# A change to a kernel

A Trainium2 kernel in raw Bass. Each change is traced through the code before it is run; then its result is given, and at the end why.

## The inputs

From the reference program:

~~~python
D_MODEL = 1024
BATCH = 1
SEQ = 1024
DEPTH = 1
DEC_BATCH = 8
DEC_SEQ = 1
PAST_LEN = 256
PAGE_SIZE = 128
RET_HEADS = 4
RET_DK = 128
RET_DV = 256
RET_CHUNK = 128
RET_QK = RET_HEADS * RET_DK
RET_V = RET_HEADS * RET_DV
ATT_GROUPS = ((128, 1), (512, 4), (2048, 16))
N_GROUPS = 3
HEADS_PER_GROUP = 4
ATT_HEADS = N_GROUPS * HEADS_PER_GROUP
HEAD_DIM = 64
ATT_BLOCK = 128
ATT_W = ATT_HEADS * HEAD_DIM
ATT_OUT = HEADS_PER_GROUP * HEAD_DIM
D_FF = -(-8 * D_MODEL // (3 * 256)) * 256
COL_SIZES = (RET_QK, RET_QK, RET_V, RET_V, ATT_W, ATT_W, ATT_W, D_MODEL, D_MODEL)
D_IN = 2 * RET_QK + 2 * RET_V + 3 * ATT_W + 2 * D_MODEL
RMS_EPS = 1e-6
GN_EPS = 1e-5
kernel_name = 'retention_dilated_attn_hybrid_step'
_drawn_inputs = setup_inputs
def setup_inputs(seed: int = 0) -> dict:
    key = jax.random.key(seed)
    ks = jax.random.split(key, 16)
    f32 = jnp.float32
    nrm = jax.random.normal
    wl = [min(w, PAST_LEN) for (w, _) in ATT_GROUPS]
    return {
        'x_prompt': nrm(ks[0], (BATCH, SEQ, D_MODEL), f32),
        'x_sample': nrm(ks[1], (DEC_BATCH, DEC_SEQ, D_MODEL), f32),
        'state_ret': nrm(ks[2], (DEPTH, DEC_BATCH, RET_HEADS, RET_DK, RET_DV), f32),
        'cache_kv_w128': nrm(ks[3], (DEPTH, DEC_BATCH, wl[0], 2, HEADS_PER_GROUP, HEAD_DIM), f32),
        'cache_kv_w512': nrm(ks[4], (DEPTH, DEC_BATCH, wl[1], 2, HEADS_PER_GROUP, HEAD_DIM), f32),
        'cache_kv_w2048': nrm(ks[5], (DEPTH, DEC_BATCH, wl[2], 2, HEADS_PER_GROUP, HEAD_DIM), f32),
        'norm_mix': 1.0 + 0.01 * nrm(ks[6], (DEPTH, D_MODEL), f32),
        'w_in': nrm(ks[7], (DEPTH, D_MODEL, D_IN), f32) * D_MODEL ** -0.5,
        'w_ret_branch': nrm(ks[8], (DEPTH, RET_V, D_MODEL), f32) * RET_V ** -0.5,
        'w_att_branch': nrm(ks[9], (DEPTH, ATT_OUT, D_MODEL), f32) * ATT_OUT ** -0.5,
        'w_out': nrm(ks[10], (DEPTH, D_MODEL, D_MODEL), f32) * D_MODEL ** -0.5,
        'norm_ffn': 1.0 + 0.01 * nrm(ks[11], (DEPTH, D_MODEL), f32),
        'w_gate_up': nrm(ks[12], (DEPTH, D_MODEL, 2 * D_FF), f32) * D_MODEL ** -0.5,
        'w_down': nrm(ks[13], (DEPTH, D_FF, D_MODEL), f32) * D_FF ** -0.5,
        'norm_final': 1.0 + 0.01 * nrm(ks[14], (D_MODEL,), f32),
    }
def setup_inputs(seed=0):
    import zlib
    import numpy as np
    out = dict(_drawn_inputs(seed))
    spreads = {}
    factors = {'norm_mix': 3.446, 'norm_ffn': 7.862, 'norm_final': 5.747}
    for name, (base, spread) in spreads.items():
        noise = np.random.default_rng([zlib.crc32(name.encode()), seed]).standard_normal(out[name].shape)
        drawn = base * np.exp(spread * noise) if base else spread * noise
        out[name] = __import__('jax').numpy.asarray(drawn.astype(out[name].dtype))
    for name, factor in factors.items():
        out[name] = (out[name] * factor).astype(out[name].dtype)
    return out
~~~

## The kernel

This version passes the check below. Parts that the changes do not touch are left out, as marked.

~~~python
from contextlib import ExitStack
import numpy as np
import concourse.bass as bass
from concourse import mybir
F32 = mybir.dt.float32
F32R = mybir.dt.float32r
ALU = mybir.AluOpType
ACT = mybir.ActivationFunctionType
AX_X = mybir.AxisListType.X
ds = bass.ds
P = 128
D = 1024
SEQ = 1024
SAMPLES = 8
TOKENS = SEQ + SAMPLES
PIECES = 3
PIECE = TOKENS // PIECES
KT = D // P
HEADS, DK, DV = 4, 128, 256
# ... lines 20 to 23 left out
AH, HD = 4, 64
PAST = (128, 256, 256)
D_FF = 2816
# ... lines 27 to 34 left out
S_ROWS = 64 + SAMPLES
# ... lines 36 to 45 left out
U_OUT = U_ATT + 8
U_DOWN = U_OUT + 8
FF_CHUNKS = (8, 7, 7)
U_FINAL = U_DOWN + 8 * len(FF_CHUNKS)
HALF, QUAD, KH = TOKENS // 2, TOKENS // 4, KT // 2
PAIRS_FF = D_FF // (2 * P)
PRODUCTS, SNAPS, COMBOS = 7, 4, 4
# ... lines 53 to 67 left out
T_MERGE = T_SAMPLE + 10
T_NORM2 = T_MERGE + 4
T_END = T_NORM2 + 4
VT, VS, KT_, KS, SC, UP, OUT_, OUTER, OS, TURN, TS = 0, 4, 5, 7, 8, 10, 14, 18, 22, 23, 27
# ... lines 72 to 78 stand in the diff
X_NORM = ((0, 1, 2), (3, 4, 5), (6, 7), (8,))
LATE_AT = ((0, 1), (0, 2), (0, 4), (0, 5), (0, 6), (0, 7), (3, 5), (4, 0), (4, 3), (4, 4), (7, 1), (7, 2), (7, 3), (7, 4))
ATT_SLOT = 4
POOL_LOW = 6
K_STORES = ((0, 0, 0, 0), (0, 1, 0, 0), (1, 2, 0, 0), (2, 3, 1, 1))
CONSTS = {}
_at = 0
for _name, _n in (("ident", P), ("ones", P), ("eye8", 64), ("tail", HEADS), ("gamma_c", HEADS),
# ... lines 87 to 90 left out
def tables():
# ... lines 92 to 110 left out
    for n in range(SAMPLES):
        for h in range(AH):
            row = n * AH + h
# ... lines 114 to 118 left out
    for name, (at, n) in CONSTS.items():
# ... lines 120 to 130 left out
class Place:
    def __init__(self, first, per=0, turn=None):
        assert first % 2 == 0 and per % 2 == 0
        self.first, self.per, self.turn = first, per, turn
    def n(self, j):
        at = self.first + j
        return at if self.turn is None else self.turn * self.per + at
    def half(self, j):
        at = (self.first + j) // 2
        return at if self.turn is None else self.turn * (self.per // 2) + at
class Steps:
# ... lines 142 to 146 left out
    def settle(self):
        self.eng.wait_ge(self.sem, self.count if self.shift is None else self.shift + self.count)
# ... lines 149 to 151 left out
    def leave(self, turns):
        count, self.shift, per = self.saved
        assert self.count - count == per, (self.count - count, per)
        self.count = count + per * turns
def wait(eng, sem, value):
    if not isinstance(value, int) or value > 0:
        eng.wait_ge(sem, value)
def build(nc, a, out):
    ctx = ExitStack()
    with ctx:
        def sb(name, shape, dt=F32, stack=ctx):
            return stack.enter_context(nc.sbuf_tensor(name, shape, dt))
        def scratch(name, shape):
            return nc.dram_tensor(name, shape, F32, kind="Internal").ap()
        def sem(name):
            return ctx.enter_context(nc.semaphore(name))
        a_hi = sb("a_hi", [P, KT, TOKENS], F32R)
        with ExitStack() as s:
            gate_a = sb("gate_a", [P, 2, TOKENS], stack=s)
        a_lo = sb("a_lo", [P, KT, TOKENS], F32R)
        with ExitStack() as s:
            wide = sb("wide", [P, KT, TOKENS], stack=s)
        s_lo = sb("s_lo", [P, KT, TOKENS], F32R)
        with ExitStack() as s:
            w_raw = sb("w_raw", [P, 2, KT, P], stack=s)
            w_part = sb("w_part", [P, 2, 2, KT, P], F32R, stack=s)
# ... lines 178 to 182 left out
        def const(name, rows=P):
            at, n = CONSTS[name]
            return consts[0:rows, at:at + n]
# ... lines 186 to 190 left out
        with ExitStack() as s:
            stage = sb("stage", [P, 2, TOKENS], stack=s)
            with ExitStack() as r:
                decay = sb("decay", [P, HEADS, P], stack=r)
                inner = sb("inner", [P, HEADS, P], stack=r)
                q_t = sb("q_t", [P, TOKENS], stack=r)
# ... lines 197 to 207 left out
                s_kparts = sb("s_kparts", [S_ROWS, SAMPLES, DK], F32R, stack=r)
                s_vparts = sb("s_vparts", [S_ROWS, DV], F32R, stack=r)
                s_ktok = sb("s_ktok", [SAMPLES, DK], stack=r)
                s_khigh = sb("s_khigh", [SAMPLES, DK], F32R, stack=r)
                s_klow = sb("s_klow", [SAMPLES, DK], stack=r)
                s_vtok = sb("s_vtok", [SAMPLES, DV], stack=r)
                s_qmask = sb("s_qmask", [P, SAMPLES, SAMPLES], stack=r)
# ... lines 215 to 252 left out
        with ExitStack() as s:
            temp = sb("temp", [P, 2, TOKENS], stack=s)
            s2_hi = sb("s2_hi", [P, KH, HALF], F32R, stack=s)
            with ExitStack() as r:
                s4_hi = sb("s4_hi", [P, KH, HALF], F32R, stack=r)
# ... lines 258 to 260 left out
                snap = sb("snap", [P, SNAPS, HALF], stack=r)
                h_out = sb("h_out", [P, 2, TOKENS], stack=r)
# ... lines 263 to 267 left out
        with ExitStack() as s:
            unit_ps = [s.enter_context(nc.psum_tensor(f"unit_ps{g}", [P, PIECES, 512], F32)) for g in range(2)]
# ... lines 270 to 297 left out
        w_split = sem("w_split")
        unit_done = sem("unit_done")
        unit_free = [sem(f"unit_free{g}") for g in range(2)]
        task_done = [sem(f"task_done{b}") for b in range(2)]
        task_free = [sem(f"task_free{b}") for b in range(2)]
        a_ready = sem("a_ready")
# ... lines 304 to 308 left out
        masked_ready = sem("masked_ready")
# ... lines 310 to 336 left out
        s_raw = sem("s_raw")
        s_high = sem("s_high")
        s_ready = sem("s_ready")
# ... lines 340 to 343 left out
        product_done = sem("product_done")
        snap_done = sem("snap_done")
        combined = sem("combined")
# ... lines 347 to 349 left out
        h_stored = sem("h_stored")
        h_loaded = [sem(f"h_loaded{k}") for k in range(KT)]
        h_high = sem("h_high")
        h_ready = sem("h_ready")
# ... lines 354 to 370 left out
        first, second = slice(0, HALF), slice(HALF, TOKENS)
        def moving(s, k):
            return ((a_hi[:, k, first], a_lo[:, k, first]),
                    (a_hi[:, KH + k, first], a_lo[:, KH + k, first]),
                    (s2_hi[:, k, :], s_lo[:, k, first]),
                    (a_hi[:, k, second], s_lo[:, KH + k, second]),
                    (a_lo[:, k, second], s_lo[:, k, second]),
                    (a_hi[:, KH + k, second], a_lo[:, KH + k, second]),
                    (s4_hi[:, k, :], s_lo[:, KH + k, first]))[s]
        def part_slot(s):
            return slots_a[:, s] if s < 4 else slots_b[:, s - 4]
        def source(s, raw):
# ... lines 383 to 388 stand in the diff
            if g == 0:
                return ap[:, ds(t * P, tokens)]
            if g == 1:
                start = (t // 4) * 512 + t % 4 if isinstance(t, int) else t
# ... lines 393 to 396 left out
        def _(sp):
            def load(pl, j, kt, src):
                wait(sp, w_split, pl.n(j) - 1)
                sp.dma_start(w_raw[:, j % 2, 0:kt, :], src).then_inc(w_loaded[j % 2], 16)
# ... lines 401 to 414 left out
            for b in range(2):
                sp.wait_ge(task_free[b], CHUNKS + 1)
            sp.dma_start(x_spill.rearrange("k p t -> p k t"), wide[:]).then_inc(x_spilled, 16)
            for b in range(2):
                sp.wait_ge(task_free[b], T_RET // 2)
# ... lines 420 to 457 left out
            for s in range(2):
                sp.wait_ge(w_split, U_ATT - 1 + s)
                for m in range(ATT_SLOT * s, ATT_SLOT * (s + 1)):
                    at = 2 * (m % ATT_SLOT)
                    sp.dma_start(w_raw[:, s, at:at + 2, :], w_att[:, :, m * P:(m + 1) * P]).then_inc(w_loaded[s], 16)
            sp.wait_ge(w_split, U_ATT + ATT_SLOT)
            sp.dma_start(w_raw[:, 0], w_out[:, :, 0:P]).then_inc(w_loaded[0], 16)
            sp.wait_ge(spilled[1], 16 * 17)
            sp.wait_ge(unit_done, U_ATT)
# ... lines 467 to 478 left out
            sp.wait_ge(unit_done, U_OUT)
            x_load(0)
            for m in range(KT):
                if m + 2 < KT:
                    load(Place(U_OUT), m + 2, KT, w_out[:, :, (m + 2) * P:(m + 3) * P])
                elif m + 2 == KT:
                    sp.wait_ge(w_split, U_DOWN)
                    pair_load(0, raw_a, 0)
                sp.wait_ge(unit_free[m % 2], Place(U_OUT).half(m) + 1)
# ... lines 488 to 493 left out
            sp.wait_ge(unit_done, U_DOWN)
            pair_load(1, raw_b, 0)
            def h_store(t):
                sp.wait_ge(h_done, t * 2 + 2)
                sp.dma_start(h_spill[ds(t * 2, 2)].rearrange("f p t -> p f t"), h_out[:]).then_inc(h_stored, 16)
# ... lines 499 to 507 stand in the diff
            def row_load(c, k):
                wait(sp, h_loaded[k], 16 * c)
                sp.dma_start(h_rows(c)[1][:, k, :].bitcast(F32), h_spill[sum(FF_CHUNKS[:c]) + k]).then_inc(h_loaded[k], 16)
            last = PRODUCTS * (2 * PAIRS_FF - 1)
# ... lines 512 to 514 left out
            sp.wait_ge(h_stored, 16 * (PAIRS_FF - 1))
            sp.wait_ge(product_done, last + 5)
            for k in range(KH):
                row_load(0, k)
# ... lines 519 to 525 stand in the diff
            sp.wait_ge(x2_stored, 16 * KT)
# ... lines 527 to 532 stand in the diff
                row_load(1, k)
                if k + 4 < KT:
                    down_load(0, k + 4)
            for m in range(2):
                down_load(1, m)
            sp.wait_ge(unit_done, U_DOWN + 8)
            for k in range(FF_CHUNKS[2]):
# ... lines 540 to 544 left out
            sp.wait_ge(unit_done, U_FINAL)
# ... lines 546 to 561 left out
        def _(pool):
            def split(pl, j, kt, replaced=None):
                s = j % 2
                pool.wait_ge(w_loaded[s], pl.half(j) * 16 + 16)
                wait(pool, unit_done, pl.n(j) - 1 if replaced is None else replaced)
                raw, part = w_raw[:, s, 0:kt, :], w_part[:, s, :, 0:kt, :]
                one = const("ones").unsqueeze(1).to_broadcast([P, kt, P])
                pool.tensor_tensor(part[:, 0], raw, one, ALU.mult).then_inc(w_high, 1)
# ... lines 570 to 577 left out
            for s in range(2):
# ... lines 579 to 581 left out
                raw, part = w_raw[:, s], w_part[:, s]
# ... lines 583 to 601 left out
            def pair_weights(t, x, raw, begun=None):
                b11, b12 = raw[:, 0:KH, 0:P], raw[:, 0:KH, P:2 * P]
                b21, b22 = raw[:, KH:KT, 0:P], raw[:, KH:KT, P:2 * P]
# ... lines 605 to 631 left out
            for c, nf in enumerate(FF_CHUNKS):
                at = 2 if c == 0 else 0
# ... lines 634 to 637 left out
        def _(pe):
            ident = const("ident")
            def unit(pl, j, kt, hi, lo, ready=None, between=None, at=None):
                s = j % 2
                slot, k0, weights = at or (s, 0, pl.n(j) + 1)
                pe.wait_ge(w_split, weights)
                wait(pe, unit_free[s], pl.half(j))
                for k in range(kt):
                    if between:
                        between(k)
                    if ready:
                        pe.wait_ge(ready[0], ready[1] + k + 1)
                    for part, (w, x) in enumerate(((0, hi), (0, lo), (1, hi))):
                        for n in range(PIECES):
                            mm = pe.matmul(unit_ps[s][:, n, 0:PIECE], w_part[:, slot, w, k0 + k, :],
                                           x[:, k, n * PIECE:(n + 1) * PIECE],
                                           start=(k == 0 and part == 0), stop=(k == kt - 1 and part == 2))
                mm.then_inc(unit_done, 1)
                if between:
                    between(kt)
# ... lines 658 to 750 left out
            def ret_stage(pl, up, heads):
                for j in range(6):
                    unit(up, j, KT, a_hi, a_lo,
                         between=lambda k: ret_task(pl, up, heads, RET_AT[j, k]) if (j, k) in RET_AT else None)
# ... lines 755 to 767 left out
            def tile_scores(pl, nth, buf, prev, tiles):
# ... lines 769 to 771 left out
                for t in range(tiles):
                    for pair in range(2):
                        at = (2 * t + pair) * keys
                        for e in range(2):
                            half = slice(64 * e, 64 * e + 64)
# ... lines 777 to 786 left out
            def tile_values(pl, e, buf, prev, tiles, v_tiles):
                ps = begin(pl, 4 + e)
                for t in range(tiles):
                    for pair in range(2):
                        at, col = (2 * t + pair) * HD, (2 * pair + e) * HD
# ... lines 792 to 804 left out
            def beside(*args):
                def between(k):
                    for j in range(TILE_TASKS):
                        if TILE_AT[j] == k:
                            tile_task(j, *args)
# ... lines 810 to 816 left out
            with pe.Fori(0, 3) as i:
                for x in range(2):
                    up = Place(U_GROUPS + 2 * x, 4, i)
                    unit(up, 0, KT, a_hi, a_lo,
                         between=beside(Place(T_TILES0 + 6 * x, 12, i), i * 2 + (1 + x), (1 + x) % 2, True, 1,
# ... lines 822 to 826 left out
            for x in range(2):
                unit(Place(U_GATES + 2), x, KT, a_hi, a_lo,
                     between=beside(Place(T_FREE1 + 6 * x), 8 + x, x, False, 2, (2 * x, 2 * x + 1)))
            with pe.Fori(0, 2) as i:
                for x in range(2):
                    unit(Place(U_GATES + 4, 2, i), x, KT, a_hi, a_lo,
                         between=beside(Place(T_PREV1 + 6 * x, 12, i), i * 2 + (10 + x), x, True, 1,
# ... lines 834 to 836 left out
            with pe.Fori(0, 2) as i:
                for x in range(2):
                    unit(Place(U_GATES + 10, 2, i), x, KT, a_hi, a_lo,
                         between=beside(Place(T_FREE2 + 6 * x, 12, i), i * 2 + (14 + x), x, False, 2,
# ... lines 841 to 879 left out
            def late_tasks(m):
                def between(k):
                    for j in range(T_NORM2 - T_SAMPLE):
                        if LATE_AT[j] == (m, k):
                            if j < T_MERGE - T_SAMPLE:
                                sample_task(j)
                            else:
                                merge_task(j - (T_MERGE - T_SAMPLE))
# ... lines 888 to 890 left out
            for b in range(2):
                pe.wait_ge(task_free[b], T_NORM2 // 2)
            for m in range(KT):
                slot = m // ATT_SLOT
                unit(Place(U_ATT), m, 2, ao_hi, ao_lo, at=(slot, 2 * (m % ATT_SLOT), U_ATT + ATT_SLOT * (slot + 1)))
            with pe.Fori(0, KT // 2) as i:
                for j in range(2):
                    unit(Place(U_OUT, 2, i), j, KT, b_hi, b_lo, ready=(b_ready, 0))
            def product(t, x, s, ready=None):
                ps = (z_ps[x], q_ps, z_ps[x], r_ps, z_ps[x], q_ps, r_ps)[s]
                more = s in (2, 4, 6)
# ... lines 902 to 908 stand in the diff
                            mm = pe.matmul(ps[:, n, 0:QUAD], part_slot(s)[:, w, k, :], a[:, n * QUAD:(n + 1) * QUAD],
                                           start=(k == 0 and part == 0 and not more), stop=(k == KH - 1 and part == 2),
                                           skip_group_check=more)
                mm.then_inc(product_done, 1)
            def combos_by(t, x, n):
                pe.wait_ge(combined, t * (2 * COMBOS) + (COMBOS * x + n))
            def snaps_by(t, x, n):
                pe.wait_ge(snap_done, t * (2 * SNAPS) + (SNAPS * x + n))
            def pair(t, x, start=False):
                if start and x == 0:
                    pe.wait_ge(unit_free[0], U_DOWN // 2)
                if start and x == 1:
# ... lines 921 to 939 stand in the diff
                combos_by(t, x, 1)
                product(t, x, 5)
# ... lines 942 to 948 stand in the diff
            pair(0, 1, True)
# ... lines 950 to 974 stand in the diff
                n = P if t < CHUNKS else SAMPLES
                wait(pe, y_ready, t - 2)
                for k in range(KT):
                    mm = pe.transpose(y_ps[t % 3][0:n, k // 4, (k % 4) * P:(k % 4 + 1) * P], wide[:, k, t * P:t * P + n], ident)
                mm.then_inc(y_turned, 1)
        @block.scalar
        def _(act):
            def full(pl, j):
                act.wait_ge(task_done[j % 2], pl.half(j) + 1)
# ... lines 984 to 992 stand in the diff
            act.dma_start(consts[:], a["c_small"]).then_inc(const_loaded, 16)
            act.dma_start(gains[:], a["norm_gains"]).then_inc(gains_loaded, 16)
            def turned(t):
                n = P if t < CHUNKS else SAMPLES
                empty(act.activation(wide[:, 4:8, t * P:t * P + n],
                                     full(Place(0), 2 * t + 1)[:].rearrange("p (q t) -> p q t", q=4)[:, :, 0:n], ACT.Copy), 1)
            for t in range(CHUNKS + 1):
                n = P if t < CHUNKS else SAMPLES
                act.wait_ge(x_loaded[t % X_ROWS], 16 * (t // X_ROWS + 1))
                wait(act, squared, t)
# ... lines 1003 to 1005 left out
            for b in range(2):
                act.wait_ge(task_free[b], CHUNKS + 1)
            act.wait_ge(gains_loaded, 16)
            for k in range(KT):
                act.activation(a_hi[:, k, :], wide[:, k, :], ACT.Copy, scale=gains[:, 0, k:k + 1]).then_inc(a_high, 1)
            act.wait_ge(squared, CHUNKS + 1)
            for n, c in ((P, slice(0, CHUNKS)), (SAMPLES, slice(CHUNKS, CHUNKS + 1))):
                act.activation(x_factor[0:n, c], x_factor[0:n, c], ACT.Sqrt, scale=1.0 / D,
                               bias=const("eps", n)[:, 0:1]).then_inc(x_root, 1)
# ... lines 1015 to 1020 left out
            for b in range(2):
                act.wait_ge(task_free[b], T_RET // 2)
# ... lines 1023 to 1233 left out
            for b in range(2):
                act.wait_ge(task_free[b], T_MERGE // 2)
# ... lines 1236 to 1242 left out
            for m in range(KT):
                act.wait_ge(merged, m + 1)
                act.activation(b_hi[:, m, :], wide[:, m, :], ACT.Copy).then_inc(b_high, 1)
            def row_high(m):
                act.wait_ge(a_raw, m + 1)
                c = first if m < KH else slice(0, TOKENS)
                act.activation(a_hi[:, m, c], wide[:, m, c], ACT.Copy).then_inc(a_high, 1)
            def square(m):
                act.wait_ge(unit_free[m % 2], Place(U_OUT).half(m) + 1)
                act.wait_ge(summed, m + 1)
                act.activation(temp[:, 1, :], temp[:, 0, :], ACT.Square).then_inc(squared, 1)
            def sums_high(k):
                act.wait_ge(s_raw, k + 1)
                act.activation(s2_hi[:, k, :], wide[:, k, first], ACT.Copy).then_inc(s_high, 1)
                act.activation(a_hi[:, k, second], wide[:, KH + k, second], ACT.Copy).then_inc(s_high, 1)
                act.activation(a_lo[:, k, second], wide[:, k, second], ACT.Copy).then_inc(s_high, 1)
            def part(t, x, s, free=True):
                raw = (raw_a, raw_b)[x]
                act.wait_ge(pair_loaded[x], t * 16 + 16)
                if free:
                    act.wait_ge(product_done, t * (2 * PRODUCTS) + (PRODUCTS * (x - 1) + s + 1))
                if MIXED_BEFORE[s]:
                    act.wait_ge(mixed_ready, t * 8 + (4 * x + MIXED_BEFORE[s]))
                act.activation(part_slot(s)[:, 0], source(s, raw), ACT.Copy).then_inc(part_high, 1)
            def snapshot(t, x, i):
                s = (0, 2, 3, 4)[i]
                act.wait_ge(product_done, t * (2 * PRODUCTS) + (PRODUCTS * x + s + 1))
                ps = r_ps if i == 2 else z_ps[x]
                act.activation(halves(snap[:, i, :]), ps[:, :, 0:QUAD], ACT.Copy).then_inc(snap_done, 1)
# ... lines 1272 to 1302 stand in the diff
                    act.activation(temp[:, j, :], temp[:, j, :], ACT.Silu).then_inc(gate_silu, 1)
            def pair_steps(t, x, following):
                snapshot(t, x, 0)
                if following:
                    part(*following, 0)
                    part(*following, 1)
                if x == 1:
                    silu(t)
                snapshot(t, x, 1)
# ... lines 1312 to 1324 left out
            def row_part(c, k):
                hi, lo = h_rows(c)
                act.wait_ge(h_loaded[k], 16 * (c + 1))
                act.activation(hi[:, k, :], lo[:, k, :].bitcast(F32), ACT.Copy).then_inc(h_high, 1)
# ... lines 1329 to 1342 left out
        def _(dve):
# ... lines 1344 to 1360 left out
            def norm_factor(tasks):
                for b in range(2):
                    dve.wait_ge(task_free[b], tasks // 2)
# ... lines 1364 to 1370 left out
            for b in range(2):
                dve.wait_ge(task_free[b], CHUNKS + 1)
            for k in range(KT):
                dve.wait_ge(a_high, k + 1)
                dve.scalar_tensor_tensor(out=a_lo[:, k, :], in0=wide[:, k, :], scalar=gains[:, 0, k:k + 1],
                                         in1=a_hi[:, k, :].bitcast(F32), op0=ALU.mult, op1=ALU.subtract).then_inc(a_ready, 1)
# ... lines 1377 to 1382 left out
            dve.tensor_tensor(diag[:, 0:CHUNKS, :], const("ident").unsqueeze(1).to_broadcast([P, CHUNKS, P]),
                              x_factor[:, 0:CHUNKS].unsqueeze(2).to_broadcast([P, CHUNKS, P]), ALU.mult).then_inc(diag_ready, 1)
            for b in range(2):
                dve.wait_ge(task_free[b], T_RET // 2)
            scaled(Place(0), 0, v_t[:, 0, :])
            scaled(Place(0), 1, v_t[:, 1, :])
            step(dve.memset(s_kparts[:].bitcast(F32), 0.0))
            step(dve.memset(s_vparts[:].bitcast(F32), 0.0))
            step.settle()
            scaled(Place(0), 2, k_t[:])
            scaled(Place(0), 3, q_t[:], DK ** -0.5)
            dve.wait_ge(table_loaded, 16 * 2)
            dve.wait_ge(x_spilled, 16)
            def ret_slot(pl, h, j):
                if j < 2:
                    empty(dve.tensor_scalar(k_tok[:, 4 * j:4 * j + 4, :],
# ... lines 1399 to 1418 stand in the diff
                                                decay[:, ds(h, 1), :].to_broadcast([P, 4, P]), ALU.mult), SC + x)
                    q = q_t[:, 0:SEQ].rearrange("p (n t) -> p n t", t=P)
                    dve.tensor_tensor(q, q, inner[:, ds(h, 1), :].to_broadcast([P, CHUNKS, P]), ALU.mult).then_inc(q_ready, 1)
                if j in (1, 2):
                    for x in (range(UP, UP + 3) if j == 1 else (UP + 3,)):
                        ps = full(pl, x)
                        for q in range(2):
# ... lines 1426 to 1429 left out
                            else:
                                ins = dve.scalar_tensor_tensor(out=states[:, n, :], in0=states[:, n - 1, :],
                                                               scalar=const("gamma_c")[:, ds(h, 1)], in1=u,
                                                               op0=ALU.mult, op1=ALU.add)
                            if q == 0:
                                step(ins)
                                step.settle()
# ... lines 1437 to 1442 stand in the diff
                            dve.wait_ge(s_loaded, h * 16 + 16)
                        s = s_state[:, 2 * (x - OUTER):2 * (x - OUTER) + 2, :]
                        ps = full(pl, x)[:].rearrange("p (q d) -> p q d", q=2)
                        empty(dve.scalar_tensor_tensor(out=s, in0=s, scalar=const("gamma")[:, ds(h, 1)], in1=ps,
                                                       op0=ALU.mult, op1=ALU.add), x)
                if j == 3:
                    for x in (OUT_ + 2, OUT_ + 3, OS):
                        dve.wait_ge(task_free[x % 2], pl.half(x) + 1)
# ... lines 1451 to 1475 left out
            def masks8():
                return const("ident", SAMPLES)[:, 0:SAMPLES].unsqueeze(2)
            def gated(pl, j, h, v, done):
                scaled(pl, j, stage[:, j % 2, :])
                dve.wait_ge(silu_done, done)
# ... lines 1481 to 1585 left out
            def sample_outputs():
# ... lines 1587 to 1601 left out
                for part in range(2):
                    for pair in range(2):
                        for e in range(2):
                            half = slice(64 * e, 64 * e + 64)
                            src, hi = ps[half, pair, :, 2 * pair + e], ao_hi[half, pair, SEQ:TOKENS]
# ... lines 1607 to 1678 left out
            def merge_branches(pl, x, m, nth):
                ga, w = gate_a[:, x, :], flat(wide[:, ds(m, 1), :])
                dve.wait_ge(gate_a_loaded[x], nth)
                dve.tensor_tensor(pieces(ga), take(pl, x), pieces(ga), ALU.mult).then_inc(unit_free[x], 1)
                dve.wait_ge(unit_free[x], pl.half(x) + 1)
                dve.tensor_tensor(w, w, ga, ALU.add).then_inc(merged, 1)
# ... lines 1685 to 1688 left out
            for m in range(POOL_LOW, KT):
                dve.wait_ge(b_high, m + 1)
                dve.tensor_tensor(b_lo[:, m, :], wide[:, m, :], b_hi[:, m, :].bitcast(F32), ALU.subtract).then_inc(b_ready, 1)
            dve.memset(rstd[:], 0.0).then_inc(summed, 1)
            def part_low(out, raw, hi, done):
                dve.tensor_tensor(out, raw, hi.bitcast(F32), ALU.subtract).then_inc(done, 1)
            def add_square(m):
# ... lines 1696 to 1703 stand in the diff
                dve.tensor_tensor(pieces(x2), ps, pieces(x2), ALU.add).then_inc(unit_free[m % 2], 1)
# ... lines 1705 to 1718 stand in the diff
                step(dve.tensor_tensor(a21, a11, a21, ALU.subtract))
                step.settle()
# ... lines 1721 to 1738 stand in the diff
                s, i = ((1, 0), (4, 2), (5, 3), (6, 1))[n]
                ps = (q_ps, z_ps[x], q_ps, r_ps)[n]
                b, h = ((0, first), (1, second), (0, second), (1, first))[n]
                dve.wait_ge(product_done, t * (2 * PRODUCTS) + (PRODUCTS * x + s + 1))
                dve.wait_ge(snap_done, t * (2 * SNAPS) + (SNAPS * x + (SNAPS if n == 1 else i + 1)))
                dve.tensor_tensor(halves(out[:, b, h]), ps[:, :, 0:QUAD], halves(snap[:, i, :]), ALU.add).then_inc(combined, 1)
            def gate_pair(t, start=False):
                if not start:
                    dve.wait_ge(h_done, t * 2)
                for n in range(COMBOS):
                    combine(t, 0, n, temp)
                if start:
                    norm_factor(T_END)
                    dve.wait_ge(rstd_ready, 1)
# ... lines 1753 to 1761 stand in the diff
                step.settle()
                for j in range(2):
                    dve.wait_ge(gate_silu, t * 2 + (j + 1))
# ... lines 1765 to 1782 stand in the diff
                    if c == 0:
                        dve.wait_ge(x2_back[m // KH], 16)
                    x = pieces(wide[:, m, :])
                    dve.tensor_tensor(x, ps, x, ALU.add).then_inc(unit_free[m % 2], 1)
                    if c + 1 < len(FF_CHUNKS) and m < FF_CHUNKS[c + 1]:
                        row_low(c + 1, m)
            dve.wait_ge(gain_loaded, 16)
            for t in range(CHUNKS + 1):
                n, g = P if t < CHUNKS else SAMPLES, t % 3
                dve.wait_ge(act_step, 2 * t + 2)
                wait(dve, y_stored[g], 16 * (t // 3))
# ... lines 1794 to 1796 left out
                dve.scalar_tensor_tensor(out=y_row[0:n, g, :].rearrange("p (a b) -> p a b", a=2), in0=ps,
                                         scalar=fin[0:n, g, 1:2], in1=gain_row[0:n, :].rearrange("p (a b) -> p a b", a=2),
                                         op0=ALU.mult, op1=ALU.mult).then_inc(y_ready, 1)
# ... lines 1800 to 1823 left out
~~~

## The check

Each version is built for the chip and then run in the instruction-level simulator with its race detector on. The run must end, and the outputs must be finite and agree with the reference within bounds. A version can fail by a data race, a semaphore race, a deadlock, NaN or inf, wrong values, a read of memory that it has not written, or a refusal by the build. The simulator fills memory that was never written with NaN and refuses most reads of bytes that still belong to an earlier tile.

## Change 1, to the kernel above

~~~diff
--- before.py
+++ after.py
@@ -72,7 +72,7 @@
 RET_AT = {(0, 2 + j): j for j in range(6)}
 RET_AT.update({(1, 0): 6, (1, 1): 7, (1, 2): 8, (1, 3): 9, (1, 5): 10, (1, 6): 11, (1, 7): 12, (2, 0): 13})
 RET_AT.update({(2, 1 + j): 14 + j for j in range(7)})
-RET_AT.update({(3, 0): 21, (3, 3): 22, (4, 2): 23, (4, 3): 24, (4, 4): 25, (4, 5): 26, (4, 6): 27})
+RET_AT.update({(3, 0): 21, (3, 3): 22, (4, 4): 23, (4, 5): 24, (4, 6): 25, (4, 7): 26, (5, 1): 27})
 TILE_AT = (1, 1, 5, 6, 8, 8)
 STEPS_HEAD = 29
 X_ROWS = 4
@@ -383,6 +383,8 @@
             return (raw[:, 0:KH, 0:P], raw[:, KH:KT, 0:P], mixed[:, 1], mixed[:, 0], mixed[:, 2], mixed[:, 3],
                     raw[:, KH:KT, P:2 * P])[s]
         MIXED_BEFORE = (0, 0, 2, 1, 3, 4, 0)
+        def last_sums():
+            return h_out[:, 0, first], h_out[:, 0, second], h_out[:, 1, first], h_out[:, 1, second]
         def h_rows(c):
             return (a_hi, a_lo) if c % 2 == 0 else (b_hi, b_lo)
         def columns(ap, g, t, tokens=P):
@@ -499,9 +501,9 @@
             with sp.Fori(0, PAIRS_FF - 1) as t:
                 sp.wait_ge(part_split, t * (2 * PRODUCTS) + PRODUCTS)
                 pair_load(0, raw_a, t + 1)
-                h_store(t)
                 sp.wait_ge(part_split, t * (2 * PRODUCTS) + 2 * PRODUCTS)
                 pair_load(1, raw_b, t + 1)
+                h_store(t)
             def down_load(c, m):
                 f0, nf = sum(FF_CHUNKS[:c]), FF_CHUNKS[c]
                 load(Place(U_DOWN), 8 * c + m, nf, w_down[:, f0:f0 + nf, m * P:(m + 1) * P])
@@ -519,7 +521,6 @@
             sp.wait_ge(product_done, last + 6)
             for k in range(KH, KT):
                 row_load(0, k)
-            h_store(PAIRS_FF - 1)
             for m in range(2, 4):
                 down_load(0, m)
             sp.wait_ge(product_done, last + PRODUCTS)
@@ -527,6 +528,7 @@
             for k in range(2):
                 sp.dma_start(wide[:, KH * k:KH * (k + 1), :], x2_spill[KH * k:KH * (k + 1)].rearrange("k p t -> p k t"))\
                   .then_inc(x2_back[k], 16)
+            h_store(PAIRS_FF - 1)
             sp.wait_ge(combined, COMBOS * 2 * PAIRS_FF)
             sp.wait_ge(h_stored, 16 * PAIRS_FF)
             for k in range(FF_CHUNKS[1]):
@@ -902,7 +904,7 @@
                 pe.wait_ge(part_split, t * (2 * PRODUCTS) + (PRODUCTS * x + s + 1))
                 for k in range(KH):
                     if ready:
-                        pe.wait_ge(ready[0], ready[1] + k * ready[2])
+                        pe.wait_ge(ready[0], ready[1][k])
                     hi, lo = moving(s, k)
                     for part, (w, a) in enumerate(((0, hi), (0, lo), (1, hi))):
                         for n in range(2):
@@ -921,19 +923,19 @@
                     for b in range(2):
                         pe.wait_ge(task_free[b], T_END // 2)
                 first_pair = start and x == 0
-                product(t, x, 0, ready=(a_ready, 2 * KT + 1, 1) if first_pair else None)
+                product(t, x, 0, ready=(a_ready, [2 * KT + 1 + k for k in range(KH)]) if first_pair else None)
                 if first_pair:
                     pe.wait_ge(unit_free[1], U_DOWN // 2)
                 else:
                     combos_by(t, x, -1)
-                product(t, x, 1, ready=(a_ready, 2 * KT + KH + 1, 1) if first_pair else None)
+                product(t, x, 1, ready=(a_ready, [2 * KT + KH + 1 + k for k in range(KH)]) if first_pair else None)
                 snaps_by(t, x, 1)
-                product(t, x, 2, ready=(s_ready, 1, 3) if first_pair else None)
+                product(t, x, 2, ready=(s_ready, (1, 4, 7, 8)) if first_pair else None)
                 if not first_pair:
                     combos_by(t, x, 0)
-                product(t, x, 3, ready=(s_ready, 2, 3) if first_pair else None)
+                product(t, x, 3, ready=(s_ready, (2, 5, 9, 10)) if first_pair else None)
                 snaps_by(t, x, 2)
-                product(t, x, 4, ready=(s_ready, 3, 3) if first_pair else None)
+                product(t, x, 4, ready=(s_ready, (3, 6, 11, 12)) if first_pair else None)
                 if first_pair:
                     for j in range(2):
                         norm_sum(j)
@@ -942,7 +944,7 @@
                 if first_pair:
                     for j in range(2, 4):
                         norm_sum(j)
-                    pe.wait_ge(s_ready, 3 * KH + 1)
+                    pe.wait_ge(s_ready, 3 * KH + 2)
                 snaps_by(t, x, 3)
                 product(t, x, 6)
             pair(0, 0, True)
@@ -950,25 +952,11 @@
             with pe.Fori(0, PAIRS_FF - 1) as t:
                 for x in range(2):
                     pair(t + 1, x)
-            def twin(kt, hi, lo):
-                for j in range(2):
-                    pe.wait_ge(w_split, U_DOWN + j + 1)
-                pe.wait_ge(combined, COMBOS * (2 * PAIRS_FF - 1) + 3)
-                for k in range(kt):
-                    pe.wait_ge(h_ready, k + 1)
+            pe.wait_ge(combined, COMBOS * (2 * PAIRS_FF - 1) + 3)
+            for c, nf in enumerate(FF_CHUNKS):
+                with pe.Fori(0, KT // 2) as i:
                     for j in range(2):
-                        for part, (w, x) in enumerate(((0, hi), (0, lo), (1, hi))):
-                            for n in range(PIECES):
-                                mm = pe.matmul(unit_ps[j][:, n, 0:PIECE], w_part[:, j, w, k, :], x[:, k, n * PIECE:(n + 1) * PIECE],
-                                               start=(k == 0 and part == 0), stop=(k == kt - 1 and part == 2))
-                        if k == kt - 1:
-                            mm.then_inc(unit_done, 1)
-            twin(FF_CHUNKS[0], *h_rows(0))
-            for c, nf in enumerate(FF_CHUNKS):
-                at = 2 if c == 0 else 0
-                with pe.Fori(0, (KT - at) // 2) as i:
-                    for j in range(2):
-                        unit(Place(U_DOWN + 8 * c + at, 2, i), j, nf, *h_rows(c), ready=(h_ready, sum(FF_CHUNKS[:c])))
+                        unit(Place(U_DOWN + 8 * c, 2, i), j, nf, *h_rows(c), ready=(h_ready, sum(FF_CHUNKS[:c])))
             for g in range(2):
                 pe.wait_ge(unit_free[g], U_FINAL // 2)
             for t in range(CHUNKS + 1):
@@ -984,9 +972,9 @@
                 return task_ps[j % 2]
             def empty(ins, j):
                 ins.then_inc(task_free[j % 2], 1)
-            def norm_root(pl):
+            def norm_root(pl, tasks):
                 n = TOKENS // 4
-                for j in range(4):
+                for j in tasks:
                     full(pl, j)
                     empty(act.activation(rstd[:, j * n:(j + 1) * n], z_ps[1][:, j % 2, 0:n], ACT.Sqrt, scale=1.0 / D,
                                          bias=const("eps")[:, 0:1]), j)
@@ -1272,31 +1260,38 @@
             for m in range(KT - 1):
                 row_high(m)
                 square(m)
+                if m == KT - 2:
+                    act.wait_ge(unit_done, U_DOWN - 1)
+                    part(0, 0, 0, False)
+                    part(0, 0, 1, False)
                 if m >= KH:
                     sums_high(m - KH)
-            act.wait_ge(unit_done, U_DOWN - 1)
-            part(0, 0, 0, False)
-            part(0, 0, 1, False)
             row_high(KT - 1)
+            act.wait_ge(s_raw, KH)
+            s2, s4, s1, s3 = last_sums()
+            act.activation(s2_hi[:, KH - 1, :], s2, ACT.Copy).then_inc(s_high, 1)
             snapshot(0, 0, 0)
             part(0, 0, 2, False)
-            sums_high(KH - 1)
+            act.activation(a_hi[:, KH - 1, second], s1, ACT.Copy).then_inc(s_high, 1)
             part(0, 0, 3, False)
-            square(KT - 1)
+            act.wait_ge(s_raw, KH + 1)
+            act.activation(a_lo[:, KH - 1, second], s3, ACT.Copy).then_inc(s_high, 1)
+            act.activation(s4_hi[:, 0:KH - 1, :], wide[:, KH:KT - 1, first], ACT.Copy).then_inc(s_high, 1)
+            act.activation(s4_hi[:, KH - 1, :], s4, ACT.Copy).then_inc(s_high, 1)
             part(0, 0, 4, False)
-            act.activation(s4_hi[:], wide[:, KH:KT, first], ACT.Copy).then_inc(s_high, 1)
             snapshot(0, 0, 1)
             part(0, 0, 5, False)
+            square(KT - 1)
             part(0, 0, 6, False)
+            snapshot(0, 0, 2)
             for s in range(3):
                 part(0, 1, s)
-            snapshot(0, 0, 2)
+            snapshot(0, 0, 3)
+            norm_root(Place(T_NORM2), (0, 1))
             part(0, 1, 3)
-            snapshot(0, 0, 3)
-            part(0, 1, 4)
-            norm_root(Place(T_NORM2))
-            part(0, 1, 5)
-            part(0, 1, 6)
+            norm_root(Place(T_NORM2), (2, 3))
+            for s in range(4, PRODUCTS):
+                part(0, 1, s)
             def silu(t):
                 for j in range(2):
                     act.wait_ge(gate_ready, t * 2 + (j + 1))
@@ -1399,20 +1394,6 @@
                                             full(pl, KT_ + j)[:].rearrange("p (q d) -> p q d", q=4),
                                             const("tail")[:, ds(h, 1)], None, ALU.mult), KT_ + j)
                 if j == 1:
-                    dve.wait_ge(task_free[KS % 2], pl.half(KS) + 1)
-                    eye = const("eye8").rearrange("p (a b) -> p a b", a=SAMPLES)
-                    step(dve.tensor_copy(s_khigh[:], s_ktok[:]))
-                    for row in (0, 32):
-                        step(dve.tensor_copy(s_vparts[row:row + SAMPLES, :], s_vtok[:]))
-                    step.settle()
-                    step(dve.tensor_tensor(s_klow[:], s_ktok[:], s_khigh[:].bitcast(F32), ALU.subtract))
-                    dve.tensor_tensor(s_vparts[64:64 + SAMPLES, :], s_vtok[:], s_vparts[0:SAMPLES, :].bitcast(F32), ALU.subtract)
-                    step.settle()
-                    for row, part in ((0, s_khigh[:].bitcast(F32)), (32, s_klow[:]), (64, s_khigh[:].bitcast(F32))):
-                        dve.tensor_tensor(s_kparts[row:row + SAMPLES], part.unsqueeze(1).to_broadcast([SAMPLES, SAMPLES, DK]),
-                                          masks8().to_broadcast([SAMPLES, SAMPLES, DK]), ALU.mult)
-                    dve.tensor_tensor(s_qmask[:], q_t[:, SEQ:TOKENS].unsqueeze(2).to_broadcast([P, SAMPLES, SAMPLES]),
-                                      eye, ALU.mult).then_inc(masked_ready, 1)
                     for x in range(2):
                         ps = full(pl, SC + x)[:].rearrange("p (q t) -> p q t", q=4)
                         empty(dve.tensor_tensor(scores_t[:, 4 * x:4 * x + 4, :], ps,
@@ -1437,6 +1418,21 @@
                             else:
                                 empty(ins, x)
                                 dve.wait_ge(task_free[x % 2], pl.half(x) + 1)
+                if j == 2:
+                    dve.wait_ge(task_free[KS % 2], pl.half(KS) + 1)
+                    eye = const("eye8").rearrange("p (a b) -> p a b", a=SAMPLES)
+                    step(dve.tensor_copy(s_khigh[:], s_ktok[:]))
+                    for row in (0, 32):
+                        step(dve.tensor_copy(s_vparts[row:row + SAMPLES, :], s_vtok[:]))
+                    step.settle()
+                    step(dve.tensor_tensor(s_klow[:], s_ktok[:], s_khigh[:].bitcast(F32), ALU.subtract))
+                    dve.tensor_tensor(s_vparts[64:64 + SAMPLES, :], s_vtok[:], s_vparts[0:SAMPLES, :].bitcast(F32), ALU.subtract)
+                    step.settle()
+                    for row, part in ((0, s_khigh[:].bitcast(F32)), (32, s_klow[:]), (64, s_khigh[:].bitcast(F32))):
+                        dve.tensor_tensor(s_kparts[row:row + SAMPLES], part.unsqueeze(1).to_broadcast([SAMPLES, SAMPLES, DK]),
+                                          masks8().to_broadcast([SAMPLES, SAMPLES, DK]), ALU.mult)
+                    dve.tensor_tensor(s_qmask[:], q_t[:, SEQ:TOKENS].unsqueeze(2).to_broadcast([P, SAMPLES, SAMPLES]),
+                                      eye, ALU.mult).then_inc(masked_ready, 1)
                 if j in (2, 3):
                     for x in (range(OUTER, OUTER + 3) if j == 2 else (OUTER + 3,)):
                         if x == OUTER:
@@ -1696,8 +1692,7 @@
                 dve.wait_ge(squared, m + (CHUNKS + 2))
                 dve.wait_ge(summed, m + 1)
                 dve.tensor_tensor(rstd[:], rstd[:], temp[:, 1, :], ALU.add).then_inc(summed, 1)
-            for m in range(KT):
-                k = m - KH
+            def residual(m):
                 ps = take(Place(U_OUT), m)
                 dve.wait_ge(x_back, 16 * (m + 1))
                 x2 = temp[:, 0, :]
@@ -1705,14 +1700,30 @@
                 dve.wait_ge(unit_free[m % 2], Place(U_OUT).half(m) + 1)
                 dve.tensor_scalar(wide[:, m, :], x2, gains[:, 1, m:m + 1], None, ALU.mult).then_inc(a_raw, 1)
                 dve.wait_ge(a_raw, m + 1)
+            def row_part_low(m):
                 dve.wait_ge(a_high, 2 * KT + m + 1)
                 c = first if m < KH else slice(0, TOKENS)
                 part_low(a_lo[:, m, c], wide[:, m, c], a_hi[:, m, c], a_ready)
-                if k < 0:
-                    add_square(m)
-                    continue
-                a11, a12 = wide[:, k, first], wide[:, m, first]
-                a21, a22 = wide[:, k, second], wide[:, m, second]
+            def quarters(k):
+                return wide[:, k, first], wide[:, KH + k, first], wide[:, k, second], wide[:, KH + k, second]
+            def sums_low(k, sums, which):
+                s2, s4, s1, s3 = sums
+                dve.wait_ge(s_high, 3 * k + which + 1)
+                if which == 0:
+                    part_low(s_lo[:, k, first], s2, s2_hi[:, k, :], s_ready)
+                elif which == 1:
+                    part_low(s_lo[:, KH + k, second], s1, a_hi[:, k, second], s_ready)
+                else:
+                    part_low(s_lo[:, k, second], s3, a_lo[:, k, second], s_ready)
+            for m in range(KH):
+                residual(m)
+                row_part_low(m)
+                add_square(m)
+            for m in range(KH, KT - 1):
+                k = m - KH
+                residual(m)
+                row_part_low(m)
+                a11, a12, a21, a22 = quarters(k)
                 dve.wait_ge(a_ready, 2 * KT + m + 1)
                 step(dve.tensor_tensor(a22, a21, a22, ALU.add))
                 step.settle()
@@ -1721,18 +1732,37 @@
                 step(dve.tensor_tensor(a11, a22, a11, ALU.subtract))
                 step.settle()
                 dve.tensor_tensor(a12, a12, a11, ALU.subtract).then_inc(s_raw, 1)
-                if m < KT - 1:
-                    add_square(m)
+                add_square(m)
                 dve.wait_ge(s_raw, k + 1)
-                dve.wait_ge(s_high, 3 * k + 1)
-                part_low(s_lo[:, k, first], a11, s2_hi[:, k, :], s_ready)
-                dve.wait_ge(s_high, 3 * k + 2)
-                part_low(s_lo[:, m, second], a22, a_hi[:, k, second], s_ready)
-                dve.wait_ge(s_high, 3 * k + 3)
-                part_low(s_lo[:, k, second], a21, a_lo[:, k, second], s_ready)
+                if m < KT - 2:
+                    for which in range(3):
+                        sums_low(k, (a11, a12, a22, a21), which)
+            k, m = KH - 1, KT - 1
+            residual(m)
+            a11, a12, a21, a22 = quarters(k)
+            s2, s4, s1, s3 = last_sums()
+            step(dve.tensor_tensor(s1, a21, a22, ALU.add))
+            step.settle()
+            dve.tensor_tensor(s2, s1, a11, ALU.subtract).then_inc(s_raw, 1)
+            step(dve.tensor_tensor(s3, a11, a21, ALU.subtract))
+            row_part_low(m)
+            b11, b12, b21, b22 = quarters(k - 1)
+            done = (b11, b12, b22, b21)
+            sums_low(k - 1, done, 0)
+            dve.wait_ge(s_raw, k + 1)
+            step.settle()
+            sums_low(k, last_sums(), 0)
+            dve.tensor_tensor(s4, a12, s2, ALU.subtract).then_inc(s_raw, 1)
+            dve.wait_ge(a_ready, 2 * KT + m + 1)
+            sums_low(k - 1, done, 1)
+            sums_low(k, last_sums(), 1)
+            dve.wait_ge(s_raw, k + 2)
+            sums_low(k - 1, done, 2)
+            sums_low(k, last_sums(), 2)
+            dve.wait_ge(s_high, 3 * KH + 2)
+            part_low(s_lo[:, KH:KT - 1, first], wide[:, KH:KT - 1, first], s4_hi[:, 0:KH - 1, :], s_ready)
+            part_low(s_lo[:, KT - 1, first], s4, s4_hi[:, KH - 1, :], s_ready)
             add_square(KT - 1)
-            dve.wait_ge(s_high, 3 * KH + 1)
-            part_low(s_lo[:, KH:KT, first], wide[:, KH:KT, first], s4_hi[:], s_ready)
             dve.wait_ge(x2_stored, 16 * KT)
             dve.wait_ge(summed, KT + 1)
             def combine(t, x, n, out):
@@ -1753,9 +1783,11 @@
                 dve.wait_ge(combined, t * (2 * COMBOS) + COMBOS)
                 for j in range(2):
                     dve.tensor_tensor(temp[:, j, :], temp[:, j, :], rstd[:], ALU.mult).then_inc(gate_ready, 1)
-            def up_pair(t):
+            def up_pair(t, between=None):
                 for n in range(COMBOS):
                     combine(t, 1, n, h_out)
+                if between:
+                    between()
                 dve.wait_ge(combined, t * (2 * COMBOS) + 2 * COMBOS)
                 for j in range(2):
                     step(dve.tensor_tensor(h_out[:, j, :], h_out[:, j, :], rstd[:], ALU.mult))
@@ -1765,18 +1797,22 @@
                     dve.tensor_tensor(h_out[:, j, :], h_out[:, j, :], temp[:, j, :], ALU.mult).then_inc(h_done, 1)
             gate_pair(0, True)
             up_pair(0)
-            with dve.Fori(0, PAIRS_FF - 1) as t:
+            with dve.Fori(0, PAIRS_FF - 2) as t:
                 step.enter(t, 2)
                 gate_pair(t + 1)
                 dve.wait_ge(h_stored, t * 16 + 16)
                 up_pair(t + 1)
-                step.leave(PAIRS_FF - 1)
+                step.leave(PAIRS_FF - 2)
             def row_low(c, k):
                 hi, lo = h_rows(c)
                 dve.wait_ge(h_high, sum(FF_CHUNKS[:c]) + k + 1)
                 part_low(lo[:, k, :], lo[:, k, :].bitcast(F32), hi[:, k, :], h_ready)
-            for k in range(FF_CHUNKS[0]):
-                row_low(0, k)
+            def first_rows():
+                for k in range(FF_CHUNKS[0]):
+                    row_low(0, k)
+            gate_pair(PAIRS_FF - 1)
+            dve.wait_ge(h_stored, 16 * (PAIRS_FF - 1))
+            up_pair(PAIRS_FF - 1, first_rows)
             for c, nf in enumerate(FF_CHUNKS):
                 for m in range(KT):
                     ps = take(Place(U_DOWN), 8 * c + m)
~~~

### Trace

1. Hunks in order.
- `RET_AT` moves tasks 23..27 to (4,4)..(4,7),(5,1).
- `last_sums()` names four halves of `h_out`.
- SP moves `h_store(t)` behind `pair_load(1, ...)`, and the last store behind the `x2_back` loads.
- `product` takes a list of `ready` values; the `s_ready` thresholds change.
- `twin` is removed; the down units all use `unit`.
- `norm_root` is split in two. The ACT start sequence is reordered.
- The DVE masked-operand block moves from `j == 1` to `j == 2`.
- The DVE residual loop is rewritten.
- `up_pair` gets `between`, and the last pair is peeled from the Fori.

2. `RET_AT`. `ret_stage` runs six units and looks up `(j, k)`; (5,1) lies within unit 5, and order 21,22,23..27 is kept. Could (5,1) wait in a ring? Unit 5 starts once unit 3 is drained. The printed slot 3 waits only up to `OS` = 22, issued at (3,3). The slots that drain 23..27 are left out, so a wait on task 27 ahead of unit 3's drain cannot be excluded from print; nothing printed shows one.

3. Masked block. Its input waits move with it: `task_free[KS % 2]` and three settles. It reads `q_t[:, SEQ:TOKENS]`, while slot 1 rewrites only `q_t[:, 0:SEQ]`. The sample product on PE comes no earlier than OUTER = 18 by its name. Before the block, DVE in slot 2 needs only task UP+3 = 13, issued at (2,0), so it does not wait on a task behind it. Step counts per head are unchanged, since slots 1 and 2 both run for each head.

4. SP loop. At trip t it waits `part_split` 14t+14 before `h_store(t)`. Does that need `h_stored` of t? Parts (t,1) need products (t,0), which need combines of gate t and of up t-1; up t-1 needs `h_stored` of t-2 only. No ring at t = 0, 5 or 9. DVE up t+1 waits 16t+16, which follows.

5. SP tail. `row_load(0, k)` waits stores 0..9 and products `last + 5` / `last + 6` (last = 7·21 = 147). Rows 0..7 come from t = 0..3, already stored. DVE's last `up_pair` does four combines, then `first_rows`, which need ACT `h_high` from those loads, issued before `h_store(10)`. `down_load(0, 2..3)` needs `w_split` U_DOWN+1 and +2, not a unit. Then `h_store(10)` waits `h_done` = 22, and `row_load(1, ...)` keeps its waits on 88 combines and 11 stores. The chain closes without a cycle.

6. Removing `twin`. Its waits were `w_split` U_DOWN+1 and +2, `combined` 87, and `h_ready`. Now `combined` 87 stands before the loop, and `unit` waits `w_split` at `pl.n(j) + 1`, `unit_free` at `pl.half(j)` and `h_ready` k+1. First trip i=0: U_DOWN+1, U_DOWN/2. Last trip i=3, j=1: U_DOWN+8. `unit_done` still rises once per unit, in order, so visible consumers (`take`, `split`) match. The Pool's first two splits are partly left out, but their counts are the same.

7. Aliasing must be settled before the residual code. `wide` is allocated in a stack that closes before `s_lo`, both [P, KT, TOKENS] of four bytes, so they appear to share addresses. That makes each `sums_low` for k=0..2 an in-place update. For k=3 the sums sit in `h_out`, so writing `s_lo` destroys the original quarters: is every reader done?
- `s_lo[:,3,first]` covers a11, read by s2 and the earlier `row_part_low(3)` (`s_raw` 4 waited), by s3 (`step.settle()` before it) and by ACT `row_high(3)` (`a_high` 20 waited).
- `s_lo[:,7,second]` covers a22, read by s1 (settled), by ACT `row_high(7)` (`a_high` 24 waited) and by `row_part_low(7)` (`a_ready` 24 waited just before).
- `s_lo[:,3,second]` covers a21, read by s1 and s3, both settled.
- `s_lo[:,7,first]` covers a12, read by s4 (`wait_ge(s_raw, k + 2)` = 5), by ACT `row_high(7)` (`a_high` 24 waited) and by `row_part_low(7)` (`a_ready` 24 waited).
- `s_lo[:,4:7,first]` is rewritten after `s_high` 14, so ACT's `s4_hi[:, 0:KH-1]` read is done.
All closed.

8. Values. Old code: a22=a21+a22, a21=a11-a21, a11=a22-a11, a12=a12-a11. New: s1=a21+a22, s2=s1-a11, s3=a11-a21, s4=a12-s2. Same. `done = (b11, b12, b22, b21)` matches (s2,s4,s1,s3).

9. Same-engine dependences. The Trainium skill's Vector-engine page warns that program order does not make a read after write safe. s1 is settled before s2; s2 is waited by `s_raw` 4 before `sums_low(3,0)` and s4; s3 is settled there too. For ACT, `s_raw` ≥ 4 implies s1, and 5 implies s3, because s4 issues after that settle.

10. `s_ready` by hand: k=0 gives 1,2,3; k=1 gives 4,5,6; m=6 is skipped; then (2,0)=7, (3,0)=8, (2,1)=9, (3,1)=10, (2,2)=11, (3,2)=12, then 13 and 14. PE lists (1,4,7,8), (2,5,9,10), (3,6,11,12), and 3·KH+2 = 14. Exact. `s_high`: 9 after k=2, s2 10, s1 11, s3 12, s4 13 and 14; the DVE waits 3k+which+1 and 14 agree.

11. ACT order as a deadlock question. Parts 0 and 1 at m=6 wait `unit_done` U_DOWN-1, already true after `square(6)`. `row_high(7)`, then `s_raw` 4, needs only `residual(7)`. `snapshot(0,0,0)` needs product 0, whose inputs are a-rows 0..3. `snapshot(0,0,1)` needs product 2, hence `s_ready` 8 and `s_high` 10, issued earlier. `square(7)` then feeds `add_square(7)`, `summed` 9 and norm_sum 0,1 after product 4. PE before product 4 wants `snap_done` 2 only, before product 6 wants 3; both precede on ACT. `combine(0,0,1)` wants 4 snapshots: `snapshot(0,0,3)` precedes `norm_root`. norm_sum 2,3 follows product 5, which needs `combined` 1; `norm_root` (2,3) is preceded only by `part(0,1,3)`, needing product 3. No ring.

12. `h_out` written early: what held those bytes? s1 is issued after `residual(7)`, whose `take` waits for the last U_OUT unit, so operand buffers of that unit that might overlap are finished. The exact overlay is left out. The next writer, `combine(0,1,0)`, waits a product of pair (0,1), behind `s_ready` 14, so ACT's and DVE's reads are over.

13. Peeled loop. Fori runs 9 trips, pairs 1..9, two steps each; `leave(9)` adds 18. Pair 10 runs straight, waiting `h_stored` 160, stores 0..9. `row_low(0, k)` runs once, before `row_low(1, ...)`, so `h_ready` stays ordered.

14. Weighing: no fault is met in the printed lines. The riskiest new access is `s_lo` written over the original quarters for k=3, closed by `step.settle()` and `dve.wait_ge(s_raw, k + 2)`. The remaining doubts are the unseen drain of tasks 23..27 and the overlay of `h_out`. The forecast is a pass.

Verdict before the run: it passes the check (chance of passing: 82 in 100).

### Result

The version failed with a data race.

~~~text
RaceCondition: Single-core race (core 0)
WRITE(snap) without proper synchronization with prior op READ(snap) which is DVE instruction #596, but this WRITE is only synchronized with DVE instructions through #595.
Prior Instruction I-9407 : DVE TensorTensor wait:S[snap_done]>=6 out=[dt.float32@h_out_set+1032:[[2064, 128], [1, 516]]] in=[dt.float32@pair_ps3_set:[[1024, 128], [512, 2], [1, 258]], dt.float32@snap_set+516:[[2064, 128], [1, 516]]] op=AluOpType.add  update:S[combined]++1
Current Instruction I-8192 : ACT Activation wait:S[product_done]>=R[Activation_tmp_8189] out=[dt.float32@snap_set+516:[[2064, 128], [1, 516]]] in=[dt.float32@pair_ps0_set:[[1024, 128], [512, 2], [1, 258]], 0, 1, 0] func=ActivationFunctionType.Copy  update:S[snap_done]++1
~~~

## Trying a fix

The prior DVE read waits `snap_done>=6` and adds slot 1 into `h_out` at 1032: it is `combine(0, 1, 3, h_out)`. The current ACT write, slot 1 from `pair_ps0`, is `snapshot(t, 0, 1)`, first for t = 1. It waits only for product 2 of (1, 0), which PE issues after `combos_by(t, x, -1)`, count 7; the reader is increment 8, awaited before product 3. Earlier, `h_store(0)` waited `h_done` 2 before `pair_load(1, raw_b, 1)`, and ACT's `part(1, 1, 0)` needs that load ahead of this snapshot. Moving `h_store(t)` behind the load cut that chain. The repair must order slot 1's overwrite after the previous pair's fourth combine. A wait in `snapshot` keeps the early load and leaves PE free. For x = 1, `silu(t)` already orders it; the other slots have counted combines.

~~~diff
--- before.py
+++ after.py
@@ -1256,4 +1256,6 @@
                 s = (0, 2, 3, 4)[i]
                 act.wait_ge(product_done, t * (2 * PRODUCTS) + (PRODUCTS * x + s + 1))
+                if i == 1:
+                    wait(act, combined, t * (2 * COMBOS) + (COMBOS * x))
                 ps = r_ps if i == 2 else z_ps[x]
                 act.activation(halves(snap[:, i, :]), ps[:, :, 0:QUAD], ACT.Copy).then_inc(snap_done, 1)
~~~

For (1, 0) the new wait is for `combined` 8, exactly the reported reader; for (0, 0) the helper drops the zero wait. No ring appears: the awaited combine needs the previous pair's products and snapshots, whose ACT work is likely all ahead, and it precedes that pair's `gate_silu` waits and `first_rows`. The `combined` increments stay in DVE order. The main risk is another access that the old store order covered silently, or an unseen overlay. Chance of passing: 82 in 100.

The patched version passed the check.

The run confirms that the fourth-combine wait closes the race and that no later fault shows in the check; the patched version was not run on a chip. It cures the fault and keeps the early load. That `part(1, 1, 0)` stands ahead of the snapshot rests on the left-out caller of `pair_steps`. For x = 1 the wait repeats what `silu(t)` gives. By the counts, moving `combos_by(t, x, 0)` before product 2 would also order the two, but it would hold that product until the fourth combine is done; it was not run.

## Why change 1 failed

A reused buffer needs an edge from its last reader to its next writer; a wait on the product that feeds the writer gives one only if that product is itself ordered after the reader. The Trainium skill's overview page calls unsynchronised concurrent access to the same memory a real hazard. Before the change the edge ran through the SP queue, from `h_done` to the load and its parts. On a chip two products run between the third combine and the overwrite, so the read would probably finish first, but nothing guarantees it.

The trace in hindsight. Step 4 stopped short. It took the moved `h_store(t)` only as a deadlock question ("No ring at t = 0, 5 or 9"). It never asked what `sp.wait_ge(h_done, t * 2 + 2)` had ordered through the `pair_load` behind it.

The reuse of `snap` was not visited for the steady loop; step 11 followed the snapshots of the first pair for rings alone. The printed `combine` table, `(1, 0), (4, 2), (5, 3), (6, 1)`, shows that slot 1 is read last. Slot 0 is covered by `combos_by(t, x, 1)` before the previous pair's product 5, and slots 2 and 3 by `combos_by(t, x, -1)` before product 1. Slot 1, for x = 0, was left to the SP order.

Step 14 accordingly left `snap` out of its remaining doubts, and its "no fault is met in the printed lines" and its forecast of a pass are false. Step 3 miscounts without effect on the result: the moved masked block holds two `step.settle()` calls, not three. The recounted arithmetic of steps 10 and 13 holds.

To carry over. When a wait is moved behind another instruction on the same issuing queue, such as a store's wait behind a load here, list every consumer of that instruction and check which buffer reuse the wait had been ordering. For a rotating snapshot buffer, check each slot's last reader against its next writer.
